# A change to a kernel

A Trainium2 kernel in raw Bass. Each change is traced through the code before it is run; then its result is given, and at the end why.

## The inputs

From the reference program:

~~~python
D_MODEL = 1024
BATCH = 1
SEQ = 512
DEPTH = 2
DEC_BATCH = 8
DEC_SEQ = 1
PAST_LEN = 256
PAGE_SIZE = 128
H_A = 4
DK_A = 128
DV_A = 128
RET_CHUNK = 128
ROPE_BASE = 10000.0
H_B = 4
DH_B = 64
DV_B = 2 * DH_B
Q_BLOCK = 128
N_BUCKETS = 32
MAX_DISTANCE = 128
H_C = 8
DH_C = 64
R_DECAY = 64
R_A = 64
R_V = 32
R_G = 160
LNX_EPS = 64e-5
W_AQ = H_A * DK_A
W_A = H_A * DV_A
W_BQK = H_B * 2 * DH_B
W_B = H_B * DV_B
W_C = H_C * DH_C
D_FF = 4 * D_MODEL
RET_COLS = 2 * W_AQ + 2 * W_A
DIFF_COLS = 2 * W_BQK + W_B
RWKV_COLS = 3 * W_C + R_DECAY + R_A + R_G
GATE_COLS = 3 * D_MODEL
IN_COLS = RET_COLS + DIFF_COLS + RWKV_COLS + GATE_COLS
EPS = 1e-6
kernel_name = 'hybrid_retention_diffattn_rwkv7_decoder_step'
~~~

The reference program's inputs, by name, type and shape:

~~~text
x_prompt: float32 [1, 512, 1024]
x_sample: float32 [8, 1, 1024]
c_prompt: float32 [1, 1024]
c_sample: float32 [8, 1024]
cache_k_diff: float32 [2, 20, 128, 4, 128]
cache_v_diff: float32 [2, 20, 128, 4, 128]
page_table: int32 [8, 2]
state_ret: float32 [2, 8, 4, 128, 128]
state_rwkv: float32 [2, 8, 8, 64, 64]
state_shift: float32 [2, 8, 1, 1824]
rel_bias: float32 [32, 4]
w_ada: float32 [2, 1024, 6144]
b_ada: float32 [2, 6144]
norm1: float32 [2, 1024]
norm2: float32 [2, 1024]
w_in: float32 [2, 1024, 8480]
qk_norm_q: float32 [2, 64]
qk_norm_k: float32 [2, 64]
lambda_q1: float32 [2, 64]
lambda_k1: float32 [2, 64]
lambda_q2: float32 [2, 64]
lambda_k2: float32 [2, 64]
subln_diff: float32 [2, 128]
mu_shift: float32 [2, 1824]
w0: float32 [2, 512]
w_decay_up: float32 [2, 64, 512]
a0: float32 [2, 512]
w_a_up: float32 [2, 64, 512]
w_g_up: float32 [2, 160, 512]
v0: float32 [1, 512]
w_v_down: float32 [1, 512, 32]
w_v_up: float32 [1, 32, 512]
k_k: float32 [2, 512]
k_a: float32 [2, 512]
r_k: float32 [2, 8, 64]
lnx_g: float32 [2, 512]
lnx_b: float32 [2, 512]
w_up_a: float32 [2, 512, 1024]
w_up_b: float32 [2, 512, 1024]
w_up_c: float32 [2, 512, 1024]
w_out: float32 [2, 1024, 1024]
w_ff1: float32 [2, 1024, 4096]
w_ff2: float32 [2, 4096, 1024]
~~~

## The kernel

This version passes the check below. Parts that the changes do not touch are left out, as marked.

~~~python
import math
from contextlib import ExitStack
import numpy as np
import concourse.bass as bass
from concourse import mybir
F32 = mybir.dt.float32
F32R = mybir.dt.float32r
I32 = mybir.dt.int32
ALU = mybir.AluOpType
ACT = mybir.ActivationFunctionType
AX = mybir.AxisListType
P = 128
D = 1024
KD = D // P
SEQ = 512
MT = SEQ // P
DEC = 8
T = SEQ + DEC
# ... lines 19 to 23 left out
HA, DA = 4, 128
HB, DB, DVB = 4, 64, 128
HC, DC = 8, 64
HP = HC // 2
# ... lines 28 to 41 left out
for _n, _w in (("ident", P), ("ones", P), ("blk", P), ("inner", HA * P), ("cross", HA * P), ("keep", 2 * P),
# ... lines 43 to 63 left out
def shape_constants():
# ... lines 65 to 72 left out
    put("ident", np.eye(P))
# ... lines 74 to 78 left out
    put("cross", np.broadcast_to(np.stack([np.exp((i + 1.0) * g) for g in log_g])[None], (P, HA, P)))
    put("tail", np.exp((P - 1.0 - i)[:, None] * log_g[None]))
    put("chunk", np.broadcast_to(np.exp(P * log_g)[None], (P, HA)))
    put("gamma", np.broadcast_to(np.exp(log_g)[None], (P, HA)))
    same = (i[:, None] // CH) == (i[None, :] // CH)
    before = same & (i[:, None] < i[None, :])
# ... lines 85 to 106 left out
    scan[0:SEQ:CH] = 0
    scan[SEQ:] = 0
    put("scan", np.broadcast_to(scan[None], (P, T)))
# ... lines 110 to 133 left out
    put("laminit", np.broadcast_to(np.array([[x, 1.0 - x] for x in li])[None], (P, DEPTH, 2)))
    put("vmix", np.broadcast_to((np.arange(DEPTH) > 0)[None], (P, DEPTH)))
# ... lines 136 to 139 left out
    def next(self, by=1):
        self.j += by
        if self.i is None:
            self.base, self.j = self.base + self.j, 0
            return self.base
        return self.i * self.per + (self.base + self.j)
# ... lines 146 to 160 left out
def build(nc, a, consts, outs):
# ... lines 162 to 165 left out
    V, S, G, PE = nc.vector, nc.scalar, nc.gpsimd, nc.tensor
    with ExitStack() as ctx:
        def sb(name, n, dt=F32, p=P):
            return ctx.enter_context(nc.sbuf_tensor(name, [p, n], dt))
        def aligned(at_byte):
            return -(-at_byte // 32) * 32
        x_at = aligned(nc.sbuf_base)
        xT = sb("xT", KD * T)[:, :].rearrange("p (k t) -> p k t", k=KD)
# ... lines 174 to 179 stand in the diff
        yT = y_raw.rearrange("p (k t) -> p k t", k=12)
        modT = sb("modT", 48 * 9)[:, :].rearrange("p (k s) -> p k s", k=48)
        coef = sb("coef", KD * 9)[:, :].rearrange("p (k s) -> p k s", k=KD)
        csT = sb("csT", KD * 9)[:, :].rearrange("p (k s) -> p k s", k=KD)
        par = sb("par", NPAR)[:, :]
        rows = sb("rows", NROW)[:, :]
        cst = sb("cst", NKEPT)[:, :]
        biasD = sb("biasD", NPG * HB)[:, :].rearrange("p (g h) -> p g h", g=NPG)
# ... lines 188 to 191 left out
        pages = sb("pages", DEC * NPG, I32, 1)[:, :]
        AR = 18688
        arena_at = aligned(nc.sbuf_base)
        arena = sb("arena", AR)[:, :]
        def halves(name, where, offset, n):
            return nc.alloc_sbuf_tensor_at(name, [P, n], F32R, offset=where + 4 * offset)[:, :]
        w_split = [[halves("w_high0", arena_at, 10240, 2048), halves("w_low0", arena_at, 12288, 2048)],
                   [halves("w_high1", arena_at, 14336, 2048), halves("w_low1", arena_at, 16384, 2048)]]
# ... lines 200 to 205 stand in the diff
        def at(base, off, *dims):
            n = 1
            for d in dims:
                n *= d
            ap = base[:, off:off + n]
            if len(dims) == 2:
                return ap.rearrange("p (a b) -> p a b", a=dims[0])
            if len(dims) == 3:
# ... lines 214 to 223 left out
        ident, ones, blk = C("ident"), C("ones"), C("blk")
# ... lines 225 to 229 left out
        sems = {n: sem(n) for n in (
            "split_high", "split_ready", "split_free", "y_split", "slot0_full", "slot1_full", "slot2_full", "slot3_full", "slot0_free", "slot1_free", "slot2_free", "slot3_free", "loaded", "loaded_act", "stored",
            "pe_for_dve", "dve_for_pe", "pe_for_act", "act_for_pe", "dve_for_act", "act_for_dve",
# ... lines 233 to 235 left out
        pe_for_dve, dve_for_pe = sems["pe_for_dve"], sems["dve_for_pe"]
        pe_for_act, act_for_pe = sems["pe_for_act"], sems["act_for_pe"]
# ... lines 238 to 249 left out
        def counts():
            c = {
                "split_high": Count(split_high), "split_ready": Count(split_ready), "split_free": Count(split_free),
                "pe_full": [Count(s) for s in slot_full], "sp_free": [Count(s) for s in slot_free],
                "dve_from_pe": Count(pe_for_dve), "pe_from_dve": Count(dve_for_pe),
                "act_from_pe": Count(pe_for_act), "pe_from_act": Count(act_for_pe),
# ... lines 256 to 264 left out
                def _(g):
                    for s in sems.values():
                        g.sem_clear(s)
        def mm(out, lhsT, rhs, start=True, stop=True):
            return PE.matmul(out, lhsT, rhs, start=start, stop=stop, skip_group_check=True)
        def tr(out, in_):
            return PE.transpose(out, in_, ident[0:in_.shape[0], 0:in_.shape[0]])
        def bc(ap, shape, *dims):
            for d in dims:
                ap = ap.unsqueeze(d)
            return ap.broadcast_to(shape)
        mult, add, sub, amax = ALU.mult, ALU.add, ALU.subtract, ALU.max
# ... lines 277 to 281 left out
            def _(v):
                c["dve"](V.memset(arena[:, 4096:6144], 0.0))
# ... lines 284 to 310 left out
        with nc.Block() as block:
            @block.scalar
            def _(s):
                c["act"](S.activation(arena[0:9, 6144:7168], arena[0:9, 5120:6144], ACT.Sigmoid))
                S.sem_inc(act_for_dve, 1)
            @block.tensor
            def _(pe):
                for k in range(KD):
                    if k >= 4:
                        pe.wait_ge(dve_for_pe, c["pe_from_dve"].next())
                    for m in range(MT):
                        tr(pb[k % 4][:, m * P:(m + 1) * P], arena[:, m * D + k * P:m * D + (k + 1) * P])
                    tr(pb[4 + k % 4][:, 0:DEC], arena[0:DEC, 4096 + k * P:4096 + (k + 1) * P]).then_inc(pe_for_dve, 1)
                pe.wait_ge(dve_for_pe, c["pe_from_dve"].next(5))
                for k in range(KD):
                    t = tr(pb[0][:, k * 9:k * 9 + 9], arena[0:9, 6144 + k * P:6144 + (k + 1) * P])
                t.then_inc(pe_for_dve, 1)
                pe.wait_ge(dve_for_pe, c["pe_from_dve"].next())
                for h in range(HB):
                    mm(pb[h], tab[0:NB + 1, h:h + 1].broadcast_to([NB + 1, P]), toe[0:NB + 1, 0:512])
                    mm(pb[4 + h][:, 0:128], tab[0:NB + 1, h:h + 1].broadcast_to([NB + 1, P]),
# ... lines 332 to 336 left out
            def _(v):
                dv = c["dve"]
                for k in range(KD):
                    v.wait_ge(pe_for_dve, c["dve_from_pe"].next())
                    V.tensor_copy(xT[:, k, 0:SEQ], pb[k % 4])
                    dv(V.tensor_copy(xT[:, k, SEQ:T], pb[4 + k % 4][:, 0:DEC]))
# ... lines 343 to 356 left out
            def _(sp):
                sp.wait_ge(dve_for_sp, c["sp_from_dve"].next())
                sp.dma_start(skew.rearrange("h p u -> p h u"), at(arena, 8192, HB, TOE)).then_inc(loaded, 16)
                sp.dma_start(v_spill, arena[:, 14000:14000 + HP * T]).then_inc(loaded, 16)
                sp.wait_ge(loaded, c["loaded"].next(32))
        clear()
        with nc.Fori(0, DEPTH) as l:
# ... lines 364 to 382 left out
            def split_hi(s, ws, n, slot, u=0, first=True, acts=None):
                if first:
                    s.wait_ge(slot_full[slot], c["pe_full"][slot].next(16))
                t = S.activation(ws[n % 2][0], ring[slot][:, u * 2048:(u + 1) * 2048], ACT.Copy)
                if acts is not None:
                    t = S.activation(acts[0], acts[2], ACT.Copy)
                t.then_inc(split_high, 1)
            def split_lo(v, ws, n, slot, u=0, last=True, acts=None):
                v.wait_ge(split_high, c["split_high"].next())
                t = V.tensor_tensor(ws[n % 2][1], ring[slot][:, u * 2048:(u + 1) * 2048], ws[n % 2][0].bitcast(F32), sub)
                if acts is not None:
                    t = V.tensor_tensor(acts[1], acts[2], acts[0].bitcast(F32), sub)
# ... lines 395 to 443 left out
                def _(pe):
                    for s in range(4):
                        pe.sem_inc(slot_free[s], 1)
            with nc.Block() as block:
                @block.tensor
                def _(pe):
                    tr(pb[0][:, 0:NPAR], arena[0:NPAR, 0:P]).then_inc(pe_for_dve, 1)
# ... lines 451 to 464 left out
                def _(s):
                    s.wait_ge(dve_for_act, c["act_from_dve"].next())
                    c["act"](S.activation(small[:, 6:8], small[:, 4:6], ACT.Exp))
                    S.sem_inc(act_for_dve, 1)
# ... lines 469 to 473 left out
            with nc.Block() as block:
# ... lines 475 to 487 left out
                def _(pe):
                    for i in range(3):
                        for s in range(5):
# ... lines 491 to 496 left out
                            if s:
                                pe.wait_ge(dve_for_pe, c["pe_from_dve"].next())
# ... lines 499 to 520 left out
            def norm_stage(gain, shift0, scale0, spill):
                with nc.Block() as block:
# ... lines 523 to 550 left out
                    def _(pe):
                        sq = at(arena, 0, KD, T)
                        for k in range(KD):
                            if k % 4 == 0:
                                pe.wait_ge(dve_for_pe, c["pe_from_dve"].next())
# ... lines 556 to 571 left out
                    if spill:
                        @block.sync
                        def _(sp):
                            sp.dma_start(x_spill, x_raw).then_inc(stored, 16)
                            sp.wait_ge(stored, c["stored"].next(16))
            norm_stage("norm1", 0, 8, True)
            def token_major(col0, n_blocks):
                with nc.Block() as block:
                    @block.sync
                    def _(sp):
                        for b in range(2, n_blocks):
                            load_w(sp, b % 2, w_in[:, col0 + 512 * b:col0 + 512 * (b + 1)])
                    @block.tensor
                    def _(pe):
                        for n in range(2 * n_blocks):
# ... lines 587 to 589 left out
                            for m in range(5):
                                if u == 0:
                                    pe.wait_ge(act_for_pe, c["pe_from_act"].next())
# ... lines 593 to 603 left out
                    def _(s):
                        S.sem_inc(act_for_pe, 5)
                        split_hi(s, w_split, 0, 0, 0)
                        split_hi(s, w_split, 1, 0, 1, first=False)
                        for b in range(n_blocks):
# ... lines 609 to 611 left out
                            for m in range(5):
# ... lines 613 to 616 left out
                                S.sem_inc(act_for_pe, 1)
# ... lines 618 to 620 left out
                    def _(v):
                        for n in range(2 * n_blocks):
                            split_lo(v, w_split, n, n // 2 % 2, n % 2, last=(n % 2 == 1))
            def heads_to_columns(block_fns, srcs, dst, heads=4, m_tiles=5):
                def pe_part(pe):
                    for n, src in enumerate(srcs):
                        pe.wait_ge(dve_for_pe, c["pe_from_dve"].next())
# ... lines 628 to 644 left out
            with nc.Block() as block:
# ... lines 646 to 650 left out
                st = at(arena, 15872, HA, P)
# ... lines 652 to 706 left out
                def _(pe):
                    pe_part(pe)
                    pe.wait_ge(dve_for_pe, c["pe_from_dve"].next())
                    for n in range(MT):
# ... lines 711 to 714 left out
                        pe.wait_ge(dve_for_pe, c["pe_from_dve"].next())
# ... lines 716 to 722 left out
                        pe.wait_ge(dve_for_pe, c["pe_from_dve"].next())
                    pe.wait_ge(dve_for_pe, c["pe_from_dve"].next())
# ... lines 725 to 729 left out
                    pe.wait_ge(dve_for_pe, c["pe_from_dve"].next())
# ... lines 731 to 735 left out
                    pe.wait_ge(dve_for_pe, c["pe_from_dve"].next())
# ... lines 737 to 740 left out
                def _(sp):
# ... lines 742 to 746 left out
                    sp.dma_start(Lo(ret_p).rearrange("o h d e -> d (o h) e"), st).then_inc(stored, 16)
# ... lines 748 to 771 left out
                def _(sp):
                    prefetch(sp, w_in[:, DIFF0:DIFF0 + 512], w_in[:, DIFF0 + 512:DIFF0 + 1024])
                @block.scalar
                def _(s):
                    c["act"](S.activation(sg, Z(3), ACT.Sigmoid))
                    act_root(s, ms, DA)
                @block.vector
                def _(v):
                    dv = c["dve"]
                    head_rms(v, dv, oa, sq, ms, 20, DA)
                    dv(V.tensor_tensor(sg, sg, Z(3), mult))
                    dv(V.tensor_tensor(oa, oa, sg, mult))
                    dve_part(v)
                @block.tensor
                def _(pe):
                    pe_part(pe)
# ... lines 788 to 791 left out
            with nc.Block() as block:
# ... lines 793 to 796 left out
                def _(v):
                    dv = c["dve"]
                    dv(V.tensor_scalar(BR("qn"), BR("qn"), DB ** -0.5, None, mult))
                    for n, (z, g) in enumerate(((zq, "qn"), (zk, "kn"))):
                        head_rms(v, dv, z, sq, ms[n], 40, DB)
                        zg = z.rearrange("p m (g d) -> p (m g) d", d=DB)
                        dv(V.tensor_tensor(zg, zg, bc(BR(g), [P, 40, DB], 1), mult))
                    V.sem_inc(dve_for_sp, 1)
                    dve_part(v)
                @block.scalar
                def _(s):
                    for n in range(2):
                        act_root(s, ms[n], DB)
                @block.tensor
                def _(pe):
                    pe_part(pe)
                @block.sync
                def _(sp):
                    sp.dma_start(biasT, bass.AP(tensor=skew.tensor, offset=P - 1,
                                                ap=[[TOE - 1, P], [P * TOE, HB], [1, SEQ]])).then_inc(loaded, 16)
                    sp.wait_ge(loaded, c["loaded"].next(16))
                    sp.wait_ge(dve_for_sp, c["sp_from_dve"].next())
                    for z, op, os in ((zk, k_p, k_s), (zv, v_p, v_s)):
                        sp.dma_start(Lo(op).rearrange("o (m p) h d -> p (o m) (h d)", p=P), z[:, 0:MT, :]).then_inc(stored, 16)
                        sp.dma_start(Lo(os).rearrange("b o h d -> b (o h d)"), z[0:DEC, MT, :]).then_inc(stored, 16)
                    sp.wait_ge(stored, c["stored"].next(64))
            ob = at(arena, 0, 5, 512)
            with nc.Block() as block:
# ... lines 825 to 833 left out
                def _(v):
                    dv = c["dve"]
                    for n in range(NU + 1):
                        if n < NU:
# ... lines 838 to 843 left out
                            for cc in range(2):
                                V.tensor_tensor(sn[:, cc, 0:kw], pb[2 * (n % 2) + cc][:, 0:kw], biasT[:, h, SEQ - kw:SEQ],
                                                add).then_inc(scores_read, 1)
# ... lines 847 to 849 left out
                        if n:
# ... lines 851 to 859 left out
                            V.scalar_tensor_tensor(aw[(n - 1) % 2][:, 0:kw], pn[:, 0, 0:kw], t8[:, 6:7], pn[:, 1, 0:kw],
                                                   mult, sub).then_inc(weights_ready, 1)
                            v.wait_ge(weights_ready, n)
                @block.scalar
                def _(s):
                    for n in range(NU + 2):
# ... lines 866 to 874 left out
                        if 1 <= n <= NU:
# ... lines 876 to 879 left out
                            S.activation(aT[(n - 1) % 2][:, 0:qb + 1, :], at(pb[4 + (n - 1) % 2], 0, MT, P)[:, 0:qb + 1, :],
                                         ACT.Copy).then_inc(turned_read, 1)
# ... lines 882 to 915 left out
            with nc.Block() as block:
# ... lines 917 to 943 left out
                def _(v):
# ... lines 945 to 947 left out
                    for b in range(DEC):
                        v.wait_ge(pe_for_dve, c["dve_from_pe"].next())
                        v.wait_ge(page_full[b % 2], 32 * (b // 2 + 1))
                        dv(V.tensor_tensor(prod, pg[b % 2], bc(pb[b % 2], [P, NPG, 512], 1), mult))
                        dv(V.tensor_reduce(scr[:, :, b, :], prod.rearrange("p g (x d) -> p g x d", d=DB), AX.X, add))
                        V.sem_inc(page_free, 1)
                        V.sem_inc(dve_for_pe, 1)
                    for g in range(NPG):
                        sg_ = scr[:, g].rearrange("p b (h c) -> p b h c", c=2)
                        dv(V.tensor_tensor(sg_, sg_, bc(biasD[:, g, :], [P, DEC, HB, 2], 1, 3), add))
                    dv(V.tensor_tensor(prod[0:DEC, 0, :], zqd[0:DEC, :], zk[0:DEC, MT, :], mult))
                    dv(V.tensor_reduce(own, prod[0:DEC, 0, :].rearrange("p (x d) -> p x d", d=DB), AX.X, add))
                    ow = own.rearrange("p (h c) -> p h c", c=2)
                    dv(V.tensor_tensor(ow, ow, bc(bias0[0:DEC], [DEC, HB, 2], 2), add))
                    dv(V.tensor_tensor(sown[0:DEC], bc(own, [DEC, DEC, 8], 1), bc(ident[0:DEC, 0:DEC], [DEC, DEC, 8], 2), mult))
# ... lines 963 to 965 left out
                    dv(V.tensor_reduce(st4[0:64, 0:1], srow[0:64], AX.X, amax))
# ... lines 967 to 972 left out
                    dv(V.tensor_tensor(comb[0:64], C("c0")[0:64], comb[0:64], sub))
# ... lines 974 to 987 left out
                def _(s):
                    s.wait_ge(dve_for_act, c["act_from_dve"].next())
                    c["act"](S.activation(srow[0:64], srow[0:64], ACT.Exp, bias=st4[0:64, 1:2],
                                          accum_out=st4[0:64, 2:3]))
                    S.sem_inc(act_for_dve, 1)
                @block.tensor
                def _(pe):
                    pe.wait_ge(dve_for_pe, c["pe_from_dve"].next())
                    for b in range(DEC):
                        if b >= 2:
                            pe.wait_ge(dve_for_pe, c["pe_from_dve"].next())
                        mm(pb[b % 2], ident[0:DEC, b:b + 1].broadcast_to([DEC, P]), zqd[0:DEC, :]).then_inc(pe_for_dve, 1)
                    pe.wait_ge(dve_for_pe, c["pe_from_dve"].next(3))
                    for g in range(NPG):
                        tr(pb[0][0:64, g * P:(g + 1) * P], scr[:, g].rearrange("p b x -> p (b x)"))
                    mm(pb[0][0:64, PAST:PAST + 1], sown[0:DEC].rearrange("p b x -> p (b x)"),
                       ones[0:DEC, 0:1]).then_inc(pe_for_dve, 1)
                    pe.wait_ge(dve_for_pe, c["pe_from_dve"].next())
# ... lines 1006 to 1008 left out
                    pe.wait_ge(dve_for_pe, c["pe_from_dve"].next())
# ... lines 1010 to 1019 left out
                    pe.wait_ge(dve_for_pe, c["pe_from_dve"].next())
                    for h in range(HB):
                        t = tr(pb[3][0:DEC, h * P:(h + 1) * P], odT[:, h * DEC:(h + 1) * DEC])
                    t.then_inc(pe_for_dve, 1)
            with nc.Block() as block:
# ... lines 1025 to 1028 left out
                def _(sp):
                    prefetch(sp, w_in[:, RW0:RW0 + 512], w_in[:, RW0 + 512:RW0 + 1024])
                @block.scalar
                def _(s):
                    act_root(s, ms, DVB)
                @block.vector
                def _(v):
                    dv = c["dve"]
                    head_rms(v, dv, ob, sq, ms, 20, DVB)
                    og = ob.rearrange("p m (g d) -> p (m g) d", d=DVB)
                    dv(V.tensor_tensor(og, og, bc(BR("subln"), [P, 20, DVB], 1), mult))
                    dve_part(v)
                @block.tensor
                def _(pe):
                    pe_part(pe)
# ... lines 1044 to 1048 left out
            r_, k_, v_ = zs[:, 0:4, :], zs[:, 4:8, :], zs[:, 8:12, :]
# ... lines 1050 to 1054 left out
            with nc.Block() as block:
                @block.sync
                def _(sp):
                    for b in range(2, 4):
                        c0 = RW0 + 512 * b
                        load_w(sp, b % 2, w_in[:, c0:min(c0 + 512, GATE0)])
                @block.tensor
                def _(pe):
                    for n in range(8):
                        fm_unit(pe, w_split, n, hT[0], hT[1], n % 2 * 4, c["pe_from_act"], pe_for_act,
                                n_tiles=4 if n < 6 else 3, first=(n % 2 == 0), last=(n % 2 == 1))
                    c["pe_from_act"].skip(4)
                @block.scalar
                def _(s):
                    S.sem_inc(act_for_pe, 4)
                    split_hi(s, w_split, 0, 0, 0)
                    split_hi(s, w_split, 1, 0, 1, first=False)
                    for b in range(4):
# ... lines 1073 to 1075 left out
                        for ct in range(4 if b < 3 else 3):
                            mc = 32 if b == 3 and ct == 2 else P
                            s.wait_ge(pe_for_act, c["act_from_pe"].next())
                            for half in range(2):
                                c["act"](S.activation(z[0:mc, 4 * b + ct, half * TH:(half + 1) * TH],
                                                      pb[4 * half + ct][0:mc, 0:TH], ACT.Copy))
                            S.sem_inc(act_for_pe, 1)
# ... lines 1083 to 1085 left out
                def _(v):
                    for n in range(8):
                        split_lo(v, w_split, n, n // 2 % 2, n % 2, last=(n % 2 == 1))
            with nc.Block() as block:
                prev_rows = arena[0:DEC, 15600:15600 + RT * P]
                prevT = at(arena, 17520, RT, DEC)
                last_rows = x_raw[0:9, 0:RT * P]
# ... lines 1093 to 1108 left out
                def _(pe):
                    pe.wait_ge(loaded, c["loaded"].base + 112)
                    for t in range(RT):
                        mc = P if t < 14 else 32
                        tr(pb[0][0:mc, t * DEC:(t + 1) * DEC], prev_rows[:, t * P:t * P + mc])
                    for t in range(RT):
                        mc = P if t < 14 else 32
                        i = tr(pb[1 + t // 4][0:9, (t % 4) * P:(t % 4) * P + mc], z[0:mc, t, SEQ - 1:T])
                    i.then_inc(pe_for_dve, 1)
                @block.vector
                def _(v):
# ... lines 1120 to 1124 left out
                    V.sem_inc(dve_for_sp, 1)
                    dv(V.tensor_copy(prevT[:, 0:14], at(pb[0], 0, 14, DEC)))
                    dv(V.tensor_copy(prevT[0:32, 14], pb[0][0:32, 14 * DEC:15 * DEC]))
                    for lo, hi, mc in ((0, 14, P), (14, 15, 32)):
                        dv(V.tensor_tensor(zs[0:mc, lo:hi, 1:SEQ], z[0:mc, lo:hi, 0:SEQ - 1], z[0:mc, lo:hi, 1:SEQ], sub))
                        dv(V.tensor_scalar(zs[0:mc, lo:hi, 0:1], z[0:mc, lo:hi, 0:1], -1.0, None, mult))
                        dv(V.tensor_tensor(zs[0:mc, lo:hi, SEQ:T], prevT[0:mc, lo:hi], z[0:mc, lo:hi, SEQ:T], sub))
                    for t in range(RT):
                        mc = P if t < 14 else 32
# ... lines 1134 to 1140 stand in the diff
            vdn = at(arena, 6240, T)
            vkeep = at(arena, 15600, HP, T)
            with nc.Block() as block:
                @block.sync
                def _(sp):
                    sp.dma_start(y3.rearrange("p k t -> p (k t)"), v_spill).then_inc(loaded, 16)
                    sp.wait_ge(dve_for_sp, c["sp_from_dve"].next())
                    sp.dma_start(v_spill, arena[:, 15600:15600 + HP * T]).then_inc(stored, 16)
                    sp.wait_ge(stored, c["stored"].next(16))
# ... lines 1150 to 1156 left out
                def _(pe):
                    pe.wait_ge(act_for_pe, c["pe_from_act"].next())
                    up(pe, w_up2, slice(0, 64), wdad).then_inc(pe_for_act, 1)
                    pe.wait_ge(act_for_pe, c["pe_from_act"].next())
                    up(pe, w_up2, slice(64, 128), wdad).then_inc(pe_for_act, 1)
                    pe.wait_ge(act_for_pe, c["pe_from_act"].next())
                    for k in range(HP):
                        for half in range(2):
                            t = mm(pb[half][0:32, 0:TH], w_vd[:, k, :], v_[:, k, half * TH:(half + 1) * TH],
                                   start=(k == 0), stop=(k == HP - 1))
                    t.then_inc(pe_for_act, 1)
                    pe.wait_ge(act_for_pe, c["pe_from_act"].next())
                    up(pe, w_vu, slice(0, 32), vdn).then_inc(pe_for_act, 1)
                    pe.wait_ge(dve_for_pe, c["pe_from_dve"].next())
# ... lines 1171 to 1174 left out
                    pe.wait_ge(dve_for_pe, c["pe_from_dve"].next())
                    for m in range(5):
                        r = P if m < MT else DEC
                        for hp in range(HP):
                            t = mm(pb[5][0:r, m * 8 + hp * 2:m * 8 + hp * 2 + 2], y3[:, hp, m * P:m * P + r], C("pair"))
                    t.then_inc(pe_for_dve, 1)
                    pe.wait_ge(dve_for_pe, c["pe_from_dve"].next())
                    for n in range(5):
                        for hp in range(HP):
                            t = tr(pb[n][0:DEC, hp * P:(hp + 1) * P], dvec[:, n, hp, :])
                    t.then_inc(pe_for_dve, 1)
                @block.scalar
                def _(s):
                    ac = c["act"]
                    ac(S.activation(wdad[0:64], wdad[0:64], ACT.Tanh))
                    S.sem_inc(act_for_pe, 1)
# ... lines 1191 to 1200 left out
                    S.sem_inc(act_for_pe, 1)
                    bias_sigmoid(z1, "a0")
                    S.sem_inc(act_for_pe, 1)
                    s.wait_ge(pe_for_act, c["act_from_pe"].next())
                    for half in range(2):
                        ac(S.activation(vdn[0:32, half * TH:(half + 1) * TH], pb[half][0:32, 0:TH], ACT.Copy))
                    S.sem_inc(act_for_pe, 1)
# ... lines 1208 to 1215 left out
                    ac(S.activation(dvec[:, 0], z0[:, :, SEQ:T], ACT.Exp))
# ... lines 1217 to 1221 left out
                    ac(S.activation(z0, y3, ACT.Exp, scale=-1.0))
# ... lines 1223 to 1225 left out
                def _(v):
# ... lines 1227 to 1232 left out
                    dv(V.tensor_tensor(y3, y3, v_, sub))
                    dv(V.scalar_tensor_tensor(vkeep, y3, vm, v_, mult, add))
                    V.sem_inc(dve_for_sp, 1)
                    dv(V.tensor_tensor(y3, y3, z2, mult))
                    dv(V.tensor_tensor(v_, v_, y3, add))
# ... lines 1238 to 1245 left out
                    for ct in range(HP):
                        ka = PR("k_a")[:, ct:ct + 1]
                        dv(V.tensor_scalar(y3[:, ct], z1[:, ct], ka, ka, mult, sub))
                    dv(V.scalar_tensor_tensor(k_, y3, 1.0, k_, add, mult))
# ... lines 1250 to 1257 left out
                    dv(V.tensor_copy(dvec[:, 1], k_[:, :, SEQ:T]))
                    dv(V.tensor_scalar(dvec[:, 2], z2[:, :, SEQ:T], -1.0, None, mult))
                    dv(V.tensor_copy(dvec[:, 3], z1[:, :, SEQ:T]))
                    dv(V.tensor_copy(dvec[:, 4], r_[:, :, SEQ:T]))
                    v.wait_ge(act_for_dve, c["dve_from_act"].next())
                    V.sem_inc(dve_for_pe, 1)
                    for ct in range(HP):
                        dv(V.tensor_tensor_scan(y3[:, ct], C("scan"), z0[:, ct], 0.0, mult, add))
                    dv(V.tensor_tensor(z0, y3, z0, sub))
                    V.sem_inc(dve_for_act, 1)
                    v.wait_ge(act_for_dve, c["dve_from_act"].next())
                    dv(V.scalar_tensor_tensor(z2, z2, -1.0, z0, mult, mult))
                    V.sem_inc(dve_for_act, 1)
                    v.wait_ge(act_for_dve, c["dve_from_act"].next())
                    dv(V.tensor_tensor(z1, z1, z0, mult))
                    dv(V.tensor_tensor(k_, k_, z0, mult))
                    dv(V.tensor_tensor(r_, r_, y3, mult))
# ... lines 1275 to 1286 stand in the diff
                    so = Lo(rwkv_s).rearrange("b (q g) i j -> g i b q j", g=2)
                    for g in range(2):
                        for b in range(DEC):
                            sp.dma_start(ds_[g * 64:(g + 1) * 64, b], sr[g, :, b]).then_inc(loaded, 16)
                    sp.wait_ge(dve_for_sp, c["sp_from_dve"].next())
                    for g in range(2):
                        for b in range(DEC):
                            sp.dma_start(so[g, :, b], ds_[g * 64:(g + 1) * 64, b]).then_inc(stored, 16)
# ... lines 1295 to 1339 stand in the diff
            ktok = at(arena, 11960, MT, 512)
            with nc.Block() as block:
                @block.tensor
                def _(pe):
                    for n, src in enumerate((v_, z1, k_)):
                        if n:
                            pe.wait_ge(dve_for_pe, c["pe_from_dve"].next())
                        for m in range(MT):
                            for hp in range(HP):
                                t = tr(pb[m][:, hp * P:(hp + 1) * P], src[:, hp, m * P:(m + 1) * P])
                        if n == 0:
                            for hp in range(HP):
                                t = tr(pb[4][0:DEC, hp * P:(hp + 1) * P], src[:, hp, SEQ:T])
                        t.then_inc(pe_for_dve, 1)
                @block.vector
                def _(v):
                    dv = c["dve"]
                    for n, dst in enumerate((vtok, btok, ktok)):
                        v.wait_ge(pe_for_dve, c["dve_from_pe"].next())
                        for m in range(MT):
                            dv(V.tensor_copy(dst[:, m], pb[m]))
                        if n == 0:
                            dv(V.tensor_copy(dst[0:DEC, MT], pb[4][0:DEC, :]))
                        V.sem_inc(dve_for_pe, 1)
            c["pe_from_dve"].skip(1)
# ... lines 1365 to 1373 left out
                def _(v):
                    c["dve"](V.memset(stb, 0.0))
            keep = C("keep", 2, P)
            level = C("level", 6, P)
            with nc.Block() as block:
                @block.tensor
                def _(pe):
                    turn = c["pe_from_dve"]
                    for m in range(MT):
# ... lines 1383 to 1385 left out
                        if m:
                            pe.wait_ge(act_for_pe, c["pe_from_act"].next())
                        for n, (left, right) in enumerate(((z1, z2), (z1, r_), (k_, z2), (k_, r_))):
                            for g in range(2):
                                gs = slice(g * 64, (g + 1) * 64)
                                for hp in range(HP):
                                    t = mm(pb[2 * n + g][:, hp * P:(hp + 1) * P], left[gs, hp, tok], right[gs, hp, tok])
                        t.then_inc(pe_for_dve, 1)
                        for lv in range(6):
                            for g in range(2):
                                pe.wait_ge(dve_for_pe, turn.next())
                                for hp in range(HP):
                                    t = mm(pb[g][:, hp * P:(hp + 1) * P], m_ba[:, g, hp, :],
                                           ident if lv == 0 else xm[:, g, hp, :])
                                t.then_inc(pe_for_dve, 1)
                            for g in range(2):
                                pe.wait_ge(dve_for_pe, turn.next())
                                for hp in range(HP):
                                    hs = slice(hp * P, (hp + 1) * P)
                                    t = mm(pb[4 + g][:, hs], m1[:, g, hp, :], ident if lv == 0 else xt[:, g, hp, :])
                                    if 0 < lv < 5:
                                        t = mm(pb[2 + g][:, hs], xt[:, g, hp, :], m1[:, g, hp, :])
                                t.then_inc(pe_for_dve, 1)
                        for cc in range(2):
# ... lines 1410 to 1413 left out
                            for hp in range(HP):
                                mm(pb[0][r, hp * P:(hp + 1) * P], z2[:, hp, tk], stb[:, hp, :], start=(hp == 0), stop=False)
# ... lines 1416 to 1423 left out
                            for hp in range(HP):
                                hs = slice(hp * P, (hp + 1) * P)
                                mm(pb[3][:, hs], btok[r, m, hs], uu[r, hs], stop=False)
                                t = mm(pb[3][:, hs], ktok[r, m, hs], vtok[r, m, hs], start=False)
                            if cc:
                                pe.wait_ge(act_for_pe, c["pe_from_act"].next())
                            for hp in range(HP):
                                t = mm(pb[2][r, hp * P:(hp + 1) * P], r_[:, hp, tk], stb[:, hp, :], start=(hp == 0), stop=False)
# ... lines 1432 to 1437 left out
                    for hp in range(HP):
                        t = tr(pb[0][:, hp * P:(hp + 1) * P], stb[:, hp, :])
                    t.then_inc(pe_for_dve, 1)
                    c["pe_from_act"].skip(1)
                @block.vector
                def _(v):
                    dv = c["dve"]
                    done = c["dve_from_pe"]
                    for m in range(MT):
                        v.wait_ge(pe_for_dve, done.next())
                        for n, (dst, kp) in enumerate(((m_ba, 0), (m_br, 1), (m_ka, 0), (m_kr, 1))):
                            for g in range(2):
                                dv(V.tensor_tensor(dst[:, g], at(pb[2 * n + g], 0, HP, P), bc(keep[:, kp], [P, HP, P], 1), mult))
                        V.sem_inc(dve_for_pe, 2)
                        for lv in range(6):
                            for g in range(2):
                                v.wait_ge(pe_for_dve, done.next())
                                dv(V.tensor_tensor(m1[:, g], at(pb[g], 0, HP, P), bc(level[:, lv], [P, HP, P], 1), mult))
                                V.sem_inc(dve_for_pe, 1)
                            for g in range(2):
                                v.wait_ge(pe_for_dve, done.next())
                                if lv == 0:
                                    V.tensor_tensor(xm[:, g], m1[:, g], bc(ident, [P, HP, P], 1), add)
                                elif lv < 5:
                                    V.tensor_tensor(xm[:, g], xm[:, g], at(pb[2 + g], 0, HP, P), add)
                                dv(V.tensor_tensor(xt[:, g], bc(ident, [P, HP, P], 1) if lv == 0 else xt[:, g],
                                                   at(pb[4 + g], 0, HP, P), add))
                                if lv < 5:
                                    V.sem_inc(dve_for_pe, 1)
                        for cc in range(2):
# ... lines 1468 to 1477 left out
                            dv(V.tensor_tensor(upd, at(pb[3], 0, HP, P), bc(blk, [P, HP, P], 1), mult))
                            dv(V.tensor_tensor(stb, stb, upd, add))
                            dv(V.tensor_tensor(stb, stb, bc(dend[:, :, 2 * m + cc], [P, HP, P], 2), mult))
# ... lines 1481 to 1485 left out
                def _(s):
                    for n in range(2 * MT):
                        r = slice(n % 2 * 64, (n % 2 + 1) * 64)
                        s.wait_ge(pe_for_act, c["act_from_pe"].next())
                        c["act"](S.activation(ytok[r, n // 2], pb[2][r], ACT.Copy))
                        S.sem_inc(act_for_pe, 1)
                @block.sync
                def _(sp):
                    sp.wait_ge(dve_for_sp, c["sp_from_dve"].next())
                    o = Lo(rwkv_p).rearrange("o (q g) i j -> g i (o q) j", g=2)
                    for g in range(2):
                        sp.dma_start(o[g], at(arena, 7264, HP, P)[g * 64:(g + 1) * 64, :, g * 64:(g + 1) * 64]).then_inc(stored, 16)
                    sp.wait_ge(stored, c["stored"].next(32))
            with nc.Block() as block:
# ... lines 1500 to 1502 left out
                pe_part, dve_part = heads_to_columns(None, [ytok], yT[:, 8:12, :])
                @block.sync
                def _(sp):
                    load_w(sp, 0, w_in[:, GATE0:GATE0 + 512])
                @block.scalar
                def _(s):
                    s.wait_ge(dve_for_act, c["act_from_dve"].next())
                    c["act"](S.activation(ms, ms, ACT.Sqrt, bias=eps_ln, scale=1.0 / DC))
                    S.sem_inc(act_for_dve, 1)
                @block.tensor
                def _(pe):
                    for m in range(5):
                        r = P if m < MT else DEC
                        mm(pb[m][0:r], gd[:, 0, m * P:m * P + r], w_g1, stop=False)
                        t = mm(pb[m][0:r], gd[0:32, 1, m * P:m * P + r], w_g2, start=False)
                    t.then_inc(pe_for_dve, 1)
                    pe_part(pe)
                @block.vector
                def _(v):
                    dv = c["dve"]
                    yg = ytok.rearrange("p m (g d) -> p (m g) d", d=DC)
                    vg = vtok.rearrange("p m (g d) -> p (m g) d", d=DC)
                    sg_ = sq.rearrange("p m (g d) -> p (m g) d", d=DC)
                    dv(V.tensor_reduce(mu_, yg, AX.X, add))
                    dv(V.tensor_scalar(mu_, mu_, 1.0 / DC, None, mult))
                    dv(V.tensor_tensor(yg, yg, bc(mu_, [P, 40, DC], 2), sub))
                    dv(V.tensor_tensor(sq, ytok, ytok, mult))
                    dv(V.tensor_reduce(ms, sg_, AX.X, add))
# ... lines 1531 to 1533 left out
                    dv(V.tensor_tensor(yg, yg, bc(ms, [P, 40, DC], 2), mult))
# ... lines 1535 to 1547 left out
            with nc.Block() as block:
# ... lines 1549 to 1552 left out
                def _(sp):
                    for q in range(6):
                        n, og = q // 2, q % 2
                        g0 = GATE0 + n * D + og * 512
                        if q:
                            load_w(sp, 0, w_in[:, g0:g0 + 512])
                        load_w4(sp, 1, L(names[n])[:, og * 512:(og + 1) * 512])
                    prefetch(sp, L("w_out")[:, 0:512], L("w_out")[:, 512:1024])
# ... lines 1561 to 1571 left out
                def _(s):
                    split_hi(s, w_split, 0, 0, 0)
                    split_hi(s, w_split, 1, 0, 1, first=False)
                    for q in range(6):
                        s.wait_ge(split_free, c["split_free"].next())
                        split_hi(s, w_split, 3 * q + 2, 1)
                        for ct in range(4):
# ... lines 1579 to 1582 left out
                            S.sem_inc(act_for_pe, 1)
# ... lines 1584 to 1632 left out
            with nc.Block() as block:
                @block.sync
                def _(sp):
                    sp.dma_start(x_raw, x_spill).then_inc(loaded, 16)
                    w1 = L("w_ff1")
                    prefetch(sp, w1[:, 0:512], w1[:, 512:1024])
                @block.tensor
                def _(pe):
                    for n in range(4):
                        if n < 2:
                            pe.wait_ge(dve_for_pe, c["pe_from_dve"].next())
                        fm_unit(pe, w_split, n, msp[0], msp[1], n % 2 * 4, c["pe_from_dve"] if n else None, pe_for_dve,
                                first=(n % 2 == 0), last=(n % 2 == 1))
                    c["pe_from_dve"].skip(4)
# ... lines 1647 to 1678 left out
            with nc.Block() as block:
# ... lines 1680 to 1691 left out
                def _(pe):
                    for n in range(16):
                        fm_unit(pe, f_split, n, hT[0], hT[1], n % 2 * 4, c["pe_from_act"], pe_for_act,
                                first=(n % 2 == 0), last=(n % 2 == 1))
                    c["pe_from_act"].skip(4)
                @block.scalar
                def _(s):
                    S.sem_inc(act_for_pe, 4)
                    split_hi(s, f_split, 0, 0, 0)
                    split_hi(s, f_split, 1, 0, 1, first=False)
                    for b in range(8):
# ... lines 1703 to 1705 left out
                        for ct in range(4):
# ... lines 1707 to 1710 left out
                            S.sem_inc(act_for_pe, 1)
# ... lines 1712 to 1732 left out
                def _(sp):
                    w2 = L("w_ff2")
                    for og in range(2):
                        for kg in range(0 if og else 2, 4):
                            load_w(sp, kg % 2, w2[kg * 1024:(kg + 1) * 1024, og * 512:(og + 1) * 512])
                @block.tensor
                def _(pe):
                    for n in range(16):
                        fm_unit(pe, f_split, n, fsp[0], fsp[1], n % 2 * 4, c["pe_from_dve"], pe_for_dve,
                                first=(n % 8 == 0), last=(n % 8 == 7))
                    c["pe_from_dve"].skip(4)
                @block.scalar
                def _(s):
                    for n in range(16):
                        if n == 9:
                            s.wait_ge(dve_for_act, c["act_from_dve"].next())
                        elif n >= 2:
                            s.wait_ge(split_free, c["split_free"].next())
                        split_hi(s, f_split, n, n // 2 % 2, n % 2, first=(n % 2 == 0), acts=ffu(n))
                    s.wait_ge(split_free, c["split_free"].next())
# ... lines 1753 to 1768 left out
        with nc.Block() as block:
            @block.tensor
            def _(pe):
                for m in range(5):
                    if m >= 3:
                        pe.wait_ge(dve_for_pe, c["pe_from_dve"].next())
                    r = P if m < MT else DEC
                    for k in range(KD):
                        t = tr(pb[2 * (m % 3) + k // 4][0:r, (k % 4) * P:(k % 4 + 1) * P], xT[:, k, m * P:m * P + r])
                    t.then_inc(pe_for_dve, 1)
            @block.vector
            def _(v):
                for m in range(5):
                    r = P if m < MT else DEC
                    v.wait_ge(pe_for_dve, c["dve_from_pe"].next())
                    for j in range(2):
                        c["dve"](V.tensor_copy(arena[0:r, m * D + j * 512:m * D + (j + 1) * 512], pb[2 * (m % 3) + j][0:r]))
                    V.sem_inc(dve_for_pe, 1)
                    V.sem_inc(dve_for_sp, 1)
            @block.sync
            def _(sp):
                for m in range(5):
                    sp.wait_ge(dve_for_sp, c["sp_from_dve"].next())
                    if m < MT:
                        sp.dma_start(y_p[0, m * P:(m + 1) * P, :], arena[:, m * D:(m + 1) * D]).then_inc(stored, 16)
                    else:
                        sp.dma_start(y_s.rearrange("b o d -> b (o d)"), arena[0:DEC, m * D:(m + 1) * D]).then_inc(stored, 16)
                sp.wait_ge(stored, c["stored"].next(80))
# ... lines 1797 to 1822 left out
~~~

## The check

Each version is built for the chip and then run in the instruction-level simulator with its race detector on. The run must end, and the outputs must be finite and agree with the reference within bounds. A version can fail by a data race, a semaphore race, a deadlock, NaN or inf, wrong values, a read of memory that it has not written, or a refusal by the build. The simulator fills memory that was never written with NaN and refuses most reads of bytes that still belong to an earlier tile.

## Change 1, to the kernel above

~~~diff
--- before.py
+++ after.py
@@ -174,6 +174,7 @@
         x_raw = xT.rearrange("p k t -> p (k t)")
         h_raw = [sb(f"h_{n}", KD * T + P - DEC, F32R)[:, :] for n in ("high", "low")]
         hT = [h[:, 0:KD * T].rearrange("p (k t) -> p k t", k=KD) for h in h_raw]
+        ring_at = aligned(nc.sbuf_base)
         ring = [sb("ring0", 4096)[:, :], sb("ring1", 4096)[:, :], None, None]
         y_at = aligned(nc.sbuf_base)
         y_raw = sb("yT", 12 * T)[:, :]
@@ -200,6 +201,8 @@
         f_split = [[halves("f_high0", y_at, 0, 2048), halves("f_low0", y_at, 2048, 2048)],
                    [halves("f_high1", y_at, 4096, 2048), halves("f_low1", arena_at, 16640, 2048)]]
         y_split = [halves("y_high", x_at, 0, HP * T), halves("y_low", x_at, HP * T, HP * T)]
+        tok_split = [halves("tok_high", x_at, 0, 2560), halves("tok_low", ring_at, 4096 + 1536, 2560)]
+        tok_place = halves("tok_place", arena_at, 0, DEC * P).rearrange("p (b n) -> p b n", b=DEC)
         m_split = [halves("m_high", arena_at, 4160, KD * T), halves("m_low", y_at, 0, KD * T)]
         ring[2], ring[3] = arena[:, 6300:10396], arena[:, 10396:14492]
         pb = [ctx.enter_context(nc.psum_tensor(f"pb{i}", [P, 512], F32))[:, :] for i in range(8)]
@@ -1134,7 +1137,7 @@
                         dv(V.scalar_tensor_tensor(zs[0:mc, t, :], zs[0:mc, t, :], PR("mu")[0:mc, t:t + 1], z[0:mc, t, :], mult, add))
             c["loaded"].skip(112)
             dvec = at(arena, 6760, 5, HP, DEC)
-            tokv = at(x_raw, 0, 5, 512)
+            tokv = [x.rearrange("p (n c) -> p n c", n=5) for x in tok_split]
             bonus = at(small, 200, 5, HC)
             dend = at(small, 256, HP, 8)
             yd = at(small, 288, HP, DEC)
@@ -1275,12 +1278,15 @@
                     dv(V.tensor_copy(dend, y3[:, :, CH - 1:SEQ:CH]))
                     v.wait_ge(pe_for_dve, c["dve_from_pe"].next())
                     for n in range(5):
-                        dv(V.tensor_copy(tokv[0:DEC, n], pb[n][0:DEC, :]))
+                        dv(V.tensor_copy(tokv[0][0:DEC, n], pb[n][0:DEC, :]))
+                        dv(V.tensor_tensor(tokv[1][0:DEC, n], pb[n][0:DEC, :], tokv[0][0:DEC, n].bitcast(F32), sub))
             ytok = at(x_raw, 0, 5, 512)
             with nc.Block() as block:
                 ds_ = at(arena, 15600, DEC, HP, DC)
                 t1 = at(arena, 17648, 2, HP, DC)
                 u = at(small, 320, 2, HP)
+                def spread(b, n):
+                    return pb[3 * (b % 2) + n // 2][:, n % 2 * 256:(n % 2 + 1) * 256]
                 @block.sync
                 def _(sp):
                     sr = L("state_rwkv").rearrange("b (q g) i j -> g i b q j", g=2)
@@ -1295,45 +1301,51 @@
                     sp.wait_ge(stored, c["stored"].next(256))
                 @block.tensor
                 def _(pe):
-                    for q in range(4):
-                        if q:
+                    pe.wait_ge(act_for_pe, c["pe_from_act"].next())
+                    for b in range(DEC):
+                        if b >= 2:
                             pe.wait_ge(dve_for_pe, c["pe_from_dve"].next())
-                        for n in range(5):
-                            x = tokv[0:DEC, n, :].rearrange("b (q g j) -> b g q j", g=2, j=DC)
-                            for b2 in range(2):
-                                for g in range(2):
-                                    b = 2 * q + b2
-                                    t = mm(pb[n][g * 64:(g + 1) * 64, b2 * 256:(b2 + 1) * 256],
-                                           ident[0:DEC, b:b + 1].broadcast_to([DEC, 64]), x[:, g])
+                        for n in (2, 0, 3, 1, 4):
+                            for g in (1, 0):
+                                for x in range(2):
+                                    row = tokv[x][0:DEC, n, :].rearrange("b (q g j) -> b g q j", g=2, j=DC)
+                                    t = mm(spread(b, n)[0:(g + 1) * 64],
+                                           tok_place[0:DEC, b, (1 - g) * 64:P], row[:, g],
+                                           start=(g == 1 and x == 0), stop=(g == 0 and x == 1))
                         t.then_inc(pe_for_dve, 1)
-                    pe.wait_ge(dve_for_pe, c["pe_from_dve"].next())
+                    pe.wait_ge(dve_for_pe, c["pe_from_dve"].next(3))
                     for hp in range(HP):
-                        t = tr(pb[5][0:DEC, hp * P:(hp + 1) * P], yd[:, hp, :])
+                        t = tr(pb[6][0:DEC, hp * P:(hp + 1) * P], yd[:, hp, :])
                     t.then_inc(pe_for_dve, 1)
+                @block.scalar
+                def _(s):
+                    S.activation(tok_place[0:DEC, :, 0:64], bc(ident[0:DEC, 0:DEC], [DEC, DEC, 64], 2), ACT.Copy, scale=0.0)
+                    c["act"](S.activation(tok_place[0:DEC, :, 64:P], bc(ident[0:DEC, 0:DEC], [DEC, DEC, 64], 2), ACT.Copy))
+                    S.sem_inc(act_for_pe, 1)
                 @block.vector
                 def _(v):
                     dv = c["dve"]
                     v.wait_ge(loaded, c["loaded"].base + 256)
-                    for q in range(4):
-                        s2 = ds_[:, 2 * q:2 * q + 2]
-                        sf, tf = s2.rearrange("p b q j -> p (b q) j"), t1.rearrange("p b q j -> p (b q) j")
-                        w3, k3, a3, b3, r3 = (at(pb[n], 0, 8, DC) for n in range(5))
-                        uf = u.rearrange("p b q -> p (b q)")
+                    for b in range(DEC):
+                        st = ds_[:, b]
+                        w3, k3, a3, b3, r3 = (spread(b, n).rearrange("p (q j) -> p q j", q=HP) for n in range(5))
+                        ub = u[:, b % 2]
+                        vv = v_[:, :, SEQ + b:SEQ + b + 1].rearrange("p q o -> p (q o)")
                         v.wait_ge(pe_for_dve, c["dve_from_pe"].next())
-                        dv(V.tensor_tensor(tf, sf, a3, mult))
-                        dv(V.tensor_reduce(uf, tf, AX.X, add))
-                        dv(V.tensor_tensor(sf, sf, w3, mult))
-                        dv(V.tensor_tensor(tf, b3, bc(uf, [P, 8, DC], 2), mult))
-                        dv(V.tensor_tensor(sf, sf, tf, add))
-                        vv = v_[:, :, SEQ + 2 * q:SEQ + 2 * q + 2].rearrange("p q b -> p b q")
-                        dv(V.tensor_tensor(t1, at(pb[1], 0, 2, HP, DC), bc(vv, [P, 2, HP, DC], 3), mult))
-                        dv(V.tensor_tensor(sf, sf, tf, add))
-                        dv(V.tensor_tensor(tf, sf, r3, mult))
-                        dv(V.tensor_reduce(yd[:, :, 2 * q:2 * q + 2].rearrange("p q b -> p b q"), t1, AX.X, add))
+                        V.tensor_tensor(t1[:, 1], k3, bc(vv, [P, HP, DC], 2), mult)
+                        dv(V.tensor_tensor(t1[:, 0], st, a3, mult))
+                        V.tensor_tensor(st, st, w3, mult)
+                        dv(V.tensor_reduce(ub, t1[:, 0], AX.X, add))
+                        dv(V.tensor_tensor(t1[:, 0], b3, bc(ub, [P, HP, DC], 2), mult))
+                        dv(V.tensor_tensor(t1[:, 0], t1[:, 0], t1[:, 1], add))
+                        dv(V.tensor_tensor(st, st, t1[:, 0], add))
+                        dv(V.tensor_tensor(t1[:, 0], st, r3, mult))
                         V.sem_inc(dve_for_pe, 1)
+                        dv(V.tensor_reduce(yd[:, :, b:b + 1].rearrange("p q o -> p (q o)"), t1[:, 0], AX.X, add))
+                    V.sem_inc(dve_for_pe, 1)
                     V.sem_inc(dve_for_sp, 1)
                     v.wait_ge(pe_for_dve, c["dve_from_pe"].next())
-                    dv(V.tensor_copy(ytok[0:DEC, MT], pb[5][0:DEC, :]))
+                    dv(V.tensor_copy(ytok[0:DEC, MT], pb[6][0:DEC, :]))
             c["loaded"].skip(256)
             vtok = at(arena, 15600, 5, 512)
             btok = at(arena, 0, MT, 512)
~~~

### Trace

1. Hunks in order.
- Hunk 1 adds `ring_at`, the base of `ring0`.
- Hunk 2 adds F32R aliases: `tok_high` over `x_raw` words 0..2560, `tok_low` over ring words 5632..8192 (`ring1` words 1536..4096), and `tok_place` over arena words 0..1024.
- Hunk 3 makes `tokv` a pair of F32R views.
- Hunk 4 writes each `pb[n]` row as high, then low, and adds `spread(b, n)` on banks 0..2 or 3..5.
- Hunk 5 replaces four two-sequence trips by eight single ones, adds a ScalarE part, moves the `yd` transpose from `pb[5]` to `pb[6]`, and changes the counts of `act_for_pe`, `dve_for_pe` and `pe_for_dve`.

2. Addresses of the aliases. `ring_at` is taken right before `ring0` is created, as `y_at` is before `yT`. `ring0` is 16384 bytes, so `ring1` follows without a gap. `tok_low` starts at word 4096 + 1536 = 5632 and ends at 5632 + 2560 = 8192, exactly the end of `ring1`. It does not enter `yT`. `tok_high` ends at 2560 of the 4160 words of `xT`. No new space is taken.

3. Is anything live in arena 0..1024? The next block writes `btok = at(arena, 0, MT, 512)`, words 0..2048, after the transposes of `v_` and `z1`. The later chunk block still reads `z1`, `z2`, `k_` and `r_`, so none of those may lie there. `v_` is `zs[:, 8:12]`, and `ktok` at 11960 fits its place (7800 + 8*520). `dvec` is at 6760, `ds_` at 15600..17648, `t1` at 17648..18160. `z0` was last read in the preceding block by `V.tensor_tensor(k_, k_, z0, mult)`. The region is therefore free during this block, closed by the placement of `btok`.

4. Is anything live in `ring1` words 1536..4096? The w_in tile there was consumed by `split_lo` for n = 7 in an earlier block. The small weights `w_up2`, `w_vd`, `w_vu`, `w_g1` and `w_g2` are defined and loaded in left-out lines. The first three are read before `tokv` is written: PE issues those matmuls before the `dvec` transposes that DVE waits on, and the Trainium skill's page "TensorE: Matmul & The Clock Gate" states that matmuls complete in program order. `w_g1` and `w_g2` are read later, and if one sat at word 1536 or above it would be overwritten. The deciding lines are left out; no printed line shows such a conflict. This stays open.

5. Splitting. DVE waits on `pe_for_dve`, then `tensor_copy` to `tokv[0][0:DEC, n]` under `dv`, then `pb[n] - high` into `tokv[1]`, also under `dv`. Only one input is in PSUM, as VectorE requires. The subtract reads the high part through `bitcast(F32)`, as `split_lo` does. Only partitions 0..7 are written, and PE reads only `[0:DEC]`. Both halves are written for n = 0..4, under names whose bytes match the reads.

6. The selector. ScalarE writes `tok_place[0:8, b, 0:64]` as ident * 0.0 and `[0:8, b, 64:128]` as ident[d, b]. Both cover b = 0..7, so all 1024 words on 8 partitions are written. Shapes are [8, 8, 64] on both sides. The second activation is under `c["act"]`, followed by `S.sem_inc(act_for_pe, 1)`; ACT is a strict FIFO, so the first precedes it. PE waits once on `act_for_pe`. One wait meets one increment.

7. The matmuls. For g = 1, lhsT is columns 0..128: 64 zeros, then 64 selectors; output is partitions 0..128 by 256 columns. Partitions 64..127 receive row g = 1, and 0..63 receive zero. For g = 0, lhsT is columns 64..128 with M = 64, and adds row g = 0 to partitions 0..63. In both, the moving view [8, 4, 64] has 256 columns and K = 8. High and low are added, so the value is close to fp32.

8. Does sharing a bank destroy a sum? n = 2 and 3 share bank 1 of the triple, n = 0 and 1 share bank 0, and n = 4 is alone. Order is 2, 0, 3, 1, 4. The start matmul of n = 3 clears bits over the whole bank, but n = 2 has already run its four matmuls. The Trainium skill's "PSUM — Partial Sum Buffer" says that `first_mm` clears bits and not data, and only groups still open are harmed. The start matmul has M = 128, so it covers all four quadrants that the others use. The accumulation is sound.

9. Bank handover. Trips b = 0 and 1 write banks 0..2 and 3..5 after the block boundary. At b = 2 PE takes one `dve_for_pe` increment, issued in DVE trip 0 after `dv(V.tensor_tensor(t1[:, 0], st, r3, mult))`, the last PSUM read of that trip. The unfenced reads of `k3` and `w3` come earlier on the FIFO queue and are followed by `dv` operations. At b = 5 PE needs trip 3's increment for banks 3..5, which matches. DVE on trip b reads one triple while PE fills the other. No bank collision is left.

10. Counts. PE waits for 6 increments over b = 2..7 and then `next(3)`: 9. DVE gives 8 in the loop and one after it: 9. The ninth follows the last fenced `yd` reduce, so the transposes read finished `yd`. `pe_for_dve` gets 8 + 1 and DVE waits 8 + 1. `dve_for_sp` keeps one increment after all state updates. `loaded` and `stored` remain 256.

11. DVE hazards. In trip b, `t1[:, 1]` is written unfenced and first read three fenced operations later. `t1[:, 0] = st*a3` is fenced before the unfenced `st = st*w3`, so the old state is used for a. The reduce into `ub` is fenced, covering `st`. Next, `b3*u`, plus `k3*v`, added to `st`, then times r3: this is the same recurrence as before. Between trips, the reduce of `t1[:, 0]` into `yd` is fenced before the next write. Trip 7 uses `u[:, 1]` and column SEQ + 7 = 519, within T = 520.

12. Shapes. `spread` gives [128, 256], viewed as [P, 4, 64]; `ds_[:, b]` is [P, 4, 64]. `vv` merges q (step 520) with a trailing size-1 dim, and the `yd` column merges step 8 likewise. Whether the view code drops a size-1 dim in `(q o)` is builder behaviour not shown. Mathematically the merged view is [P, 4] with one step, so it is representable.

13. Final write: `ytok[0:DEC, MT]`, x words 2048..2560, overlaps `tok_high` n = 4. DVE writes it only after the transpose increment, which follows all matmuls in PE order. `pb[6]` is outside both triples. That closes.

14. The printed lines show balanced semaphores, ordered banks and a correct recurrence. The riskiest new access is the `tok_low` write into `ring1`: printed order closes it against `w_up2`, `w_vd` and `w_vu`, while the place of `w_g1` and `w_g2` is not printed. The next risk is the size-1 merge at build time. Neither is shown to fail, so the forecast is a pass.

Verdict before the run: it passes the check (chance of passing: 77 in 100).

### Result

The version passed the check.

## Why change 1 passed

A near version failed with a data race:

~~~text
PsumBankConflict: PSUM bank conflict (core 0): DVE READ(pb1) and the earlier PE WRITE(pb1) both use PSUM bank 1, partitions 0-31, and nothing orders them: the earlier instruction is PE instruction #2347 and engine DVE is only synchronized with PE instructions through #2331.
Prior Instruction I-5807 :  PE Matmult out=[dt.float32@pb1_set+256:[[512, 64], [1, 256]]] in=[dt.float32r@tok_low_60_set+512:[[2560, 8], [128, 4], [1, 64]], dt.float32r@tok_place_61_set+192:[[1024, 8], [1, 64]]] start_tensor_calc=False stop_tensor_calc=True tile_size=(32, 64) tile_position=(0, 0) 
[cut]
~~~

From that version to this one:

~~~diff
--- before.py
+++ after.py
@@ -1286,4 +1286,6 @@
                 t1 = at(arena, 17648, 2, HP, DC)
                 u = at(small, 320, 2, HP)
+                def spread(b, n):
+                    return pb[3 * (b % 2) + n // 2][:, n % 2 * 256:(n % 2 + 1) * 256]
                 @block.sync
                 def _(sp):
@@ -1308,5 +1310,5 @@
                                 for x in range(2):
                                     row = tokv[x][0:DEC, n, :].rearrange("b (q g j) -> b g q j", g=2, j=DC)
-                                    t = mm(pb[n][0:(g + 1) * 64, b % 2 * 256:(b % 2 + 1) * 256],
+                                    t = mm(spread(b, n)[0:(g + 1) * 64],
                                            tok_place[0:DEC, b, (1 - g) * 64:P], row[:, g],
                                            start=(g == 1 and x == 0), stop=(g == 0 and x == 1))
@@ -1314,5 +1316,5 @@
                     pe.wait_ge(dve_for_pe, c["pe_from_dve"].next(3))
                     for hp in range(HP):
-                        t = tr(pb[5][0:DEC, hp * P:(hp + 1) * P], yd[:, hp, :])
+                        t = tr(pb[6][0:DEC, hp * P:(hp + 1) * P], yd[:, hp, :])
                     t.then_inc(pe_for_dve, 1)
                 @block.scalar
@@ -1327,5 +1329,5 @@
                     for b in range(DEC):
                         st = ds_[:, b]
-                        w3, k3, a3, b3, r3 = (at(pb[n], b % 2 * 256, HP, DC) for n in range(5))
+                        w3, k3, a3, b3, r3 = (spread(b, n).rearrange("p (q j) -> p q j", q=HP) for n in range(5))
                         ub = u[:, b % 2]
                         vv = v_[:, :, SEQ + b:SEQ + b + 1].rearrange("p q o -> p (q o)")
@@ -1344,5 +1346,5 @@
                     V.sem_inc(dve_for_sp, 1)
                     v.wait_ge(pe_for_dve, c["dve_from_pe"].next())
-                    dv(V.tensor_copy(ytok[0:DEC, MT], pb[5][0:DEC, :]))
+                    dv(V.tensor_copy(ytok[0:DEC, MT], pb[6][0:DEC, :]))
             c["loaded"].skip(256)
             vtok = at(arena, 15600, 5, 512)
~~~

The easiest place to break was the overlap of two trips. PE waits on `dve_for_pe` only from `b >= 2`, so it fills the operands of sequence b + 1 while DVE still reads those of sequence b. `spread(b, n)` returns `pb[3 * (b % 2) + n // 2]`: even trips use banks 0 to 2, odd trips banks 3 to 5. A bank is refilled only two trips later, after the increment that follows DVE's last PSUM read of it.

The near version had the same waits but chose `pb[n]` with column half `b % 2 * 256`. Both trips then shared every bank and differed only in columns. Its message shows this: a PE write to `pb1_set+256`, the odd half, is PE instruction #2347, while DVE, reading pb1, is synchronized with PE only through #2331. The DVE access is likely the `k3` read of an even trip; the cut message does not name it.

The rule is in the message and in the PSUM skill page: two engines must be kept apart by bank and quadrant, not by address. Moving the `yd` transpose to `pb[6]` keeps it off `pb[5]`, now an operand bank; the last wait orders that access too.

On a chip. No chip run of this version is shown, and a pass in the simulator leaves that open.

The trace in hindsight. The forecast was right. Step 9 decided it, with step 8 for the two operands that share a bank. Step 8 says the start matmul "covers all four quadrants that the others use", which holds: M = 128 for g = 1. Recounts agree: 6 + 3 = 9 increments of `dve_for_pe`, 8 + 1 of `pe_for_dve`, `tok_low` at words 5632 to 8192. Step 4 rested on left-out lines for the places of the small weights, and step 12 left the merge of a size-1 dimension open; the pass settles both for the simulator and the build.

To carry over. When a change lets PE fill the next trip's PSUM operands while DVE reads the current ones, check that the two trips use different banks (or quadrants); disjoint columns of one bank do not separate them.
